# A change to a kernel

A Trainium2 kernel in Tile. Each change is traced through the code before it is run; then its result is given, and at the end why.

## The inputs

From the reference program:

~~~python
D_MODEL = 1024
BATCH = 1
SEQ = 512
DEPTH = 2
CHUNK = 64
D_MIX = D_MODEL
GLA_DV = 96
GLA_DK = 48
GLA_WIDTH = 3 * D_MODEL // 8
GLA_HEADS = GLA_WIDTH // GLA_DV
GLA_KEY_WIDTH = GLA_HEADS * GLA_DK
GLA_GATE_RANK = 16
GLA_GATE_TAU = 16.0
CONV_WIDTH = D_MODEL // 4
CONV_KERNEL = 31
ATT_HEAD_DIM = 64
ATT_WIDTH = 3 * D_MODEL // 8
ATT_HEADS = ATT_WIDTH // ATT_HEAD_DIM
ATT_LEFT_CHUNKS = 8
ATT_BAND_CHUNKS = ATT_LEFT_CHUNKS + 1
ATT_BAND = ATT_BAND_CHUNKS * CHUNK
MAX_REL_DIST = 128
N_REL = 2 * MAX_REL_DIST + 1
D_FF = 4 * D_MODEL
EPS = 1e-6
NEG_INF = -1e30
IN_SIZES = (
    GLA_KEY_WIDTH,
    GLA_KEY_WIDTH,
    GLA_WIDTH,
    GLA_WIDTH,
    GLA_GATE_RANK,
    2 * CONV_WIDTH,
    ATT_WIDTH,
    ATT_WIDTH,
    ATT_WIDTH,
)
D_IN = int(sum(IN_SIZES))
IN_SPLITS = [int(s) for s in np.cumsum(IN_SIZES)[:-1]]
kernel_name = "hybrid_gla_conformer_chunkattn_encoder"
_first_inputs = setup_inputs
_narrow_inputs = setup_inputs
~~~

The reference program's inputs, by name, type and shape:

~~~text
x: float32 [1, 512, 1024]
norm_mix: float32 [2, 1024]
w_in: float32 [2, 1024, 2832]
w_gla_gate: float32 [2, 16, 192]
b_gla_gate: float32 [2, 192]
gla_norm: float32 [2, 384]
w_dw: float32 [2, 31, 256]
b_dw: float32 [2, 256]
conv_ln_g: float32 [2, 256]
conv_ln_b: float32 [2, 256]
rel_bias: float32 [2, 6, 257]
w_out: float32 [2, 1024, 1024]
norm_ffn: float32 [2, 1024]
w_up: float32 [2, 1024, 4096]
w_down: float32 [2, 4096, 1024]
norm_final: float32 [1024]
~~~

## The kernel

This version passes the check below.

~~~python
from contextlib import ExitStack, nullcontext
import concourse.bass as bass
import concourse.tile as tile
from concourse import mybir
from concourse._compat import with_exitstack
F32 = mybir.dt.float32
F32R = mybir.dt.float32r
AF = mybir.ActivationFunctionType
ALU = mybir.AluOpType
AX = mybir.AxisListType
P = 128
DM = 1024
T = 512
NT = T // P
KT = DM // P
DEPTH = 2
CHUNK = 64
NCH = T // CHUNK
GH, GDK, GDV = 4, 48, 96
GP = 64
GTAU = 16.0
CW, CK = 256, 31
AH, AD = 6, 64
FF = 4 * DM
EPS = 1e-6
NEG = -1e30
MAXREL = 128
N_IN, N_UP = 9, 32
OUT_K = ((5, 6, 3, 4), (7, 0, 1, 2))
CHA = 192 + 288
CHB = 96 + 384
CHC = 384
NC3 = 3 * P
PAIRS0 = ((0, "vv"), (2, "pp"), (4, "pp"), (6, "pp"))
PAIRS1 = ((0, "v"), (1, "v"), (2, "pp"), (4, "vv"), (6, "pv"))
GRAIN = 2
SBUFS, BBUFS, RAWBUFS, HIBUFS = 50, 4, 3, 4
SNBUFS, PSBUFS = 5, 4
LAG = 1
PACE = (
    (0, 0, 0.2),
    (0, 0, 0.5),
    (0.4, 0, 0.4),
    (0.2, 0, 0.45),
    (0.42, 0, 0.45),
    (0.5, 0.45, 0.2),
    (0.62, 1.0, 0.4),
    (0.45, 0.65),
)
NWARM = 8
C_NM, C_NF, C_DW, C_BD, C_LG, C_LB, NCOL = 0, 8, 16, 78, 80, 82, 84
K_ID, K_TRI, K_IND, K_QS, NK = 0, 128, 256, 258, 259
@with_exitstack
def encoder_kernel(
    ctx: ExitStack,
    tc: tile.TileContext,
    xT: bass.AP,
    wc: bass.AP,
    wo: bass.AP,
    wm: bass.AP,
    wta: bass.AP,
    wtb: bass.AP,
    wtc: bass.AP,
    cols_d: bass.AP,
    wgate: bass.AP,
    gnorm: bass.AP,
    relx: bass.AP,
    nfin: bass.AP,
    consts: bass.AP,
    out: bass.AP,
):
    nc = tc.nc
    cp = ctx.enter_context(tc.tile_pool(name="cp", bufs=1))
    wp = ctx.enter_context(tc.tile_pool(name="wp", bufs=1))
    sp = ctx.enter_context(tc.tile_pool(name="sp", bufs=1))
    pp = ctx.enter_context(tc.tile_pool(name="pp", bufs=1, space=bass.MemoryType.PSUM))
    def s_tile(name, dt=F32):
        return sp.tile([P, T], dt, tag="s", bufs=SBUFS, name=name)
    def small(shape, name):
        return sp.tile(shape, F32, tag="sm", bufs=24, name=name)
    def mm_ps(name):
        return pp.tile([P, T], F32, tag="mm", bufs=3, name=name)
    def aux_ps(name):
        return pp.tile([P, T], F32, tag="aux", bufs=5, name=name)
    hT = [cp.tile([P, T], F32, name=f"hT{k}") for k in range(KT)]
    kc = cp.tile([P, NK], F32, name="kc")
    ones = cp.tile([P, P], F32, name="ones")
    ones_r = cp.tile([P, P], F32R, name="ones_r")
    tri_r = cp.tile([P, P], F32R, name="tri_r")
    nf = cp.tile([P, KT], F32, name="nf")
    eps = cp.tile([P, 1], F32, name="eps")
    ksp = [cp.tile([P, 2, GH, GP], F32, name=f"ksp{i}") for i in range(2)]
    hp = [cp.tile([P, CK - 1 + T], F32, name=f"hp{i}") for i in range(2)]
    ident = kc[:, K_ID : K_ID + P]
    tri = kc[:, K_TRI : K_TRI + P]
    ind = kc[:, K_IND : K_IND + 2]
    qsc = kc[:, K_QS : K_QS + 1]
    ahead = [False]
    def prep(src, n, name):
        raw = wp.tile([P, n], F32, tag="wraw", bufs=RAWBUFS, name=f"r_{name}")
        hi = wp.tile([P, n], F32R, tag="whi", bufs=HIBUFS, name=f"h_{name}")
        lo = wp.tile([P, n], F32R, tag="wlo", bufs=HIBUFS, name=f"l_{name}")
        with tc.high_priority() if ahead[0] else nullcontext():
            nc.sync.dma_start(out=raw, in_=src)
            nc.scalar.copy(out=hi, in_=raw)
            nc.vector.tensor_tensor(out=lo, in0=raw, in1=hi.bitcast(F32), op=ALU.subtract)
        return hi, lo
    def split(full, name):
        hi = s_tile(f"{name}h", F32R)
        lo = s_tile(f"{name}l", F32R)
        nc.scalar.copy(out=hi, in_=full)
        nc.vector.tensor_tensor(out=lo, in0=full, in1=hi.bitcast(F32), op=ALU.subtract)
        return hi, lo
    def spread(ps, w, full, name):
        hi, lo = split(full, name)
        nc.tensor.matmul(out=ps, lhsT=w, rhs=hi, start=True, stop=False)
        nc.tensor.matmul(out=ps, lhsT=w, rhs=lo, start=False, stop=True)
    def scaled_split(kt, gcol, name):
        hi = s_tile(f"{name}h", F32R)
        lo = s_tile(f"{name}l", F32R)
        nc.scalar.activation(out=hi, in_=hT[kt], func=AF.Copy, scale=gcol)
        nc.vector.scalar_tensor_tensor(
            out=lo, in0=hT[kt], scalar=gcol, in1=hi.bitcast(F32), op0=ALU.mult, op1=ALU.subtract
        )
        return hi, lo
    def add_square(kt, ss, name):
        if kt == 0:
            nc.scalar.activation(out=ss, in_=hT[kt], func=AF.Square)
        else:
            sq = s_tile(f"{name}sq")
            nc.scalar.activation(out=sq, in_=hT[kt], func=AF.Square)
            nc.vector.tensor_tensor(out=ss, in0=ss, in1=sq, op=ALU.add)
    def group(ps, w, x, kts, first, last, m=P, cols=slice(0, T)):
        hi, lo = w
        n = len(kts)
        for i, kt in enumerate(kts):
            xh, xl = (a[:, cols] for a in x[kt])
            sl = slice(i * m, (i + 1) * m)
            nc.tensor.matmul(out=ps, lhsT=hi[:, sl], rhs=xh, start=first and i == 0, stop=False)
            nc.tensor.matmul(out=ps, lhsT=hi[:, sl], rhs=xl, start=False, stop=False)
            nc.tensor.matmul(out=ps, lhsT=lo[:, sl], rhs=xh, start=False, stop=last and i == n - 1)
    def col_sums(src, name, w=ones):
        pc = aux_ps(f"{name}pc")
        for j in range(NT):
            nc.tensor.matmul(
                out=pc[:, j : j + 1], lhsT=src[:, j * P : (j + 1) * P], rhs=w[:, 0:1],
                start=True, stop=True,
            )
        return pc[:, 0:NT]
    def rsqrt(n, name, alloc=None, v=None, ps=None, scale=1.0):
        names = ("y", "t", "r") if ps is None else ("y", "t", "r", "v")
        y, t, r, *rest = (
            (alloc(f"{name}{i}") if alloc else small([P, n], f"{name}{i}"))[:, 0:n] for i in names
        )
        if v is None:
            v = rest[0]
            nc.scalar.activation(out=t, in_=ps, func=AF.Ln, scale=scale, bias=eps)
            nc.vector.tensor_scalar(
                out=v, in0=ps, scalar1=scale, scalar2=EPS, op0=ALU.mult, op1=ALU.add
            )
        else:
            nc.scalar.activation(out=t, in_=v, func=AF.Ln)
        nc.scalar.activation(out=y, in_=t, func=AF.Exp, scale=-0.5)
        nc.vector.scalar_tensor_tensor(out=r, in0=y, scalar=-0.5, in1=y, op0=ALU.mult, op1=ALU.mult)
        nc.vector.tensor_tensor(out=r, in0=r, in1=v, op=ALU.mult)
        nc.vector.scalar_tensor_tensor(out=r, in0=r, scalar=1.5, in1=y, op0=ALU.add, op1=ALU.mult)
        return r
    def bcast(c, name):
        dg = s_tile(f"{name}dg")
        for j in range(NT):
            nc.vector.tensor_scalar(
                out=dg[:, j * P : (j + 1) * P], in0=ident, scalar1=c[:, j : j + 1],
                scalar2=None, op0=ALU.mult,
            )
        pb = aux_ps(f"{name}pb")
        nc.tensor.matmul(out=pb, lhsT=ones, rhs=dg, start=True, stop=True)
        return pb
    def bcast_sb(c, name):
        pb = bcast(c, name)
        rb = s_tile(f"{name}rb")
        nc.scalar.copy(out=rb, in_=pb)
        return rb
    def log_sigmoid(z, n, name):
        t = s_tile(f"{name}t")
        nc.scalar.activation(out=t[:, :n], in_=z, func=AF.Abs)
        nc.scalar.activation(out=t[:, :n], in_=t[:, :n], func=AF.Exp, scale=-1.0)
        nc.scalar.activation(out=t[:, :n], in_=t[:, :n], func=AF.Ln, bias=1.0)
        ls = s_tile(f"{name}ls")
        nc.vector.scalar_tensor_tensor(
            out=ls[:, :n], in0=z, scalar=0.0, in1=t[:, :n], op0=ALU.min, op1=ALU.subtract
        )
        return ls
    def sigmoid(z, n, name):
        ls = log_sigmoid(z, n, name)
        nc.scalar.activation(out=ls[:, :n], in_=ls[:, :n], func=AF.Exp)
        return ls
    class Steps:
        def __init__(self, gen):
            self.gen, self.due = gen, 0.0
        def go(self, n):
            self.due += n
            while self.due >= 1.0:
                self.due -= 1.0
                next(self.gen, None)
        def finish(self):
            for _ in self.gen:
                pass
    def products_us(n):
        return n * T * 3 / 2400.0
    nc.scalar.preload_act_table_set("natural_log_exp_and_others")
    nc.vector.memset(ones, 1.0)
    nc.vector.memset(eps, EPS)
    nc.vector.tensor_copy(out=ones_r, in_=ones)
    warm = aux_ps("warm")
    for i in range(NWARM):
        nc.tensor.matmul(out=warm[:, 0:P], lhsT=ones, rhs=ones, start=i == 0, stop=i == NWARM - 1)
    for i in range(2):
        nc.gpsimd.memset(ksp[i], 0.0)
        nc.gpsimd.memset(hp[i][:, 0 : CK - 1], 0.0)
    halves = (slice(0, T // 2), slice(T // 2, T))
    def final_norm(ss, c):
        n = T // 2
        nm_ = f"nf{c.start}"
        sq = s_tile(f"{nm_}sq")
        nc.scalar.activation(out=sq[:, c], in_=hT[KT - 1][:, c], func=AF.Square)
        pb = aux_ps(f"{nm_}pb")
        nc.tensor.matmul(out=pb[:, 0:n], lhsT=ones, rhs=ss[:, c], start=True, stop=False)
        nc.tensor.matmul(out=pb[:, 0:n], lhsT=ones, rhs=sq[:, c], start=False, stop=True)
        return rsqrt(n, nm_, s_tile, ps=pb[:, 0:n], scale=1.0 / DM)
    def final_scale(r, c, pairs):
        n = T // 2
        nm_ = f"nf{c.start}"
        for m0, engines in pairs:
            k = len(engines)
            o = s_tile(f"{nm_}o{m0}")
            for i in range(k):
                m = m0 + i
                oi = o[:, i * n : (i + 1) * n]
                if engines[i] == "p":
                    hn = s_tile(f"{nm_}h{m}")
                    nc.scalar.activation(
                        out=hn[:, 0:n], in_=hT[m][:, c], func=AF.Copy, scale=nf[:, m : m + 1]
                    )
                    nc.gpsimd.tensor_tensor(out=oi, in0=hn[:, 0:n], in1=r, op=ALU.mult)
                else:
                    nc.vector.scalar_tensor_tensor(
                        out=oi, in0=hT[m][:, c], scalar=nf[:, m : m + 1], in1=r,
                        op0=ALU.mult, op1=ALU.mult,
                    )
            nc.sync.dma_start(
                out=out[m0 : m0 + k, :, c].rearrange("m p t -> p m t"),
                in_=o[:, 0 : k * n].rearrange("p (m t) -> p m t", t=n),
            )
    x = [None] * KT
    ss = None
    rf = []
    for l in range(DEPTH):
        cl = cp.tile([P, NCOL], F32, name=f"cl{l}")
        if l > 0:
            nc.sync.dma_start(out=cl, in_=cols_d[l])
        wg = cp.tile([P, GH * GP], F32, name=f"wg{l}")
        gn = cp.tile([P, GH * GDV], F32, name=f"gn{l}")
        if l == 0:
            ss = s_tile("ss0")
        def w_tile(i):
            return prep(wm[l, i], KT * P, f"w{l}_{i}")
        def in_group(i, alloc=mm_ps):
            w = w_tile(i)
            ps = alloc(f"in{l}_{i}")
            group(ps, w, x, range(KT), True, True)
            return ps
        def in_pieces(i, done, alloc=mm_ps):
            w = w_tile(i)
            ps = alloc(f"in{l}_{i}")
            for k in range(0, KT, GRAIN):
                wk = tuple(a[:, k * P : (k + GRAIN) * P] for a in w)
                group(ps, wk, x, range(k, k + GRAIN), k == 0, k + GRAIN == KT)
                if k + GRAIN < KT:
                    yield products_us(GRAIN)
            done(ps)
            yield products_us(GRAIN)
        psb = [mm_ps(f"cv{l}_{c}") for c in range(3)]
        k = 0
        for n in (1, 1, 2, 2, 2):
            if l == 0:
                for i in range(n):
                    nc.sync.dma_start(out=hT[k + i], in_=xT[k + i])
                if k == 0:
                    nc.sync.dma_start(out=cl, in_=cols_d[l])
            w = prep(wc[l, :, k * NC3 : (k + n) * NC3], n * NC3, f"wc{l}_{k}")
            for i in range(n):
                kt = k + i
                if l == 0:
                    x[kt] = scaled_split(kt, cl[:, C_NM + kt : C_NM + kt + 1], f"x0_{kt}")
                    add_square(kt, ss, f"s0_{kt}")
                for c in range(3):
                    wk = tuple(a[:, i * NC3 + c * P : i * NC3 + (c + 1) * P] for a in w)
                    group(psb[c], wk, x[kt : kt + 1], [0], kt == 0, kt == KT - 1)
            k += n
        if l == 0:
            nc.sync.dma_start(out=kc, in_=consts)
            nc.sync.dma_start(out=nf, in_=nfin)
            nc.vector.tensor_copy(out=tri_r, in_=tri)
        nc.sync.dma_start(out=wg, in_=wgate[l])
        nc.sync.dma_start(out=gn, in_=gnorm[l : l + 1, :].broadcast_to([P, GH * GDV]))
        rc = rsqrt(NT, f"n1_{l}", ps=col_sums(ss, f"n1_{l}"), scale=1.0 / DM)
        psb.append(in_group(0, aux_ps))
        ahead[0] = True
        rb = bcast_sb(rc, f"n1_{l}")
        sg = []
        for c in range(2):
            b_s = s_tile(f"cb{l}_{c}")
            nc.vector.tensor_tensor(out=b_s, in0=psb[c], in1=rb, op=ALU.mult)
            sg.append(sigmoid(b_s, T, f"cs{l}_{c}"))
        for c in range(2):
            psa = psb[2 + c]
            a_s = s_tile(f"ca{l}_{c}")
            nc.vector.tensor_tensor(out=a_s, in0=psa, in1=rb, op=ALU.mult)
            nc.vector.tensor_tensor(out=hp[c][:, CK - 1 :], in0=a_s, in1=sg[c], op=ALU.mult)
        mix = [None] * KT
        def conv_steps():
            acc = [s_tile(f"acc{l}_{c}") for c in range(2)]
            def weight(c, j):
                return cl[:, C_DW + c * CK + j : C_DW + c * CK + j + 1]
            def tap(c, j):
                nc.vector.scalar_tensor_tensor(
                    out=acc[c], in0=hp[c][:, j : j + T], scalar=weight(c, j), in1=acc[c],
                    op0=ALU.mult, op1=ALU.add,
                )
            for c in range(2):
                nc.scalar.activation(
                    out=acc[c], in_=hp[c][:, 0:T], func=AF.Identity, scale=weight(c, 0),
                    bias=cl[:, C_BD + c : C_BD + c + 1],
                )
            for j in range(1, CK):
                for c in range(2):
                    tap(c, j)
                yield True
            sm = s_tile(f"lns{l}")
            nc.vector.tensor_tensor(out=sm, in0=acc[0], in1=acc[1], op=ALU.add)
            pm = aux_ps(f"lnm{l}")
            spread(pm, ones_r, sm, f"lnm{l}")
            yield True
            sq = []
            for c in range(2):
                nc.vector.scalar_tensor_tensor(
                    out=acc[c], in0=pm, scalar=-1.0 / CW, in1=acc[c], op0=ALU.mult, op1=ALU.add
                )
                q = s_tile(f"lnq{l}_{c}")
                nc.scalar.activation(out=q, in_=acc[c], func=AF.Square)
                sq.append(q)
            nc.vector.tensor_tensor(out=sq[0], in0=sq[0], in1=sq[1], op=ALU.add)
            yield True
            pv = aux_ps(f"lnp{l}")
            spread(pv, ones_r, sq[0], f"lnv{l}")
            rr = rsqrt(T, f"ln{l}", s_tile, ps=pv, scale=1.0 / CW)
            yield True
            for c in range(2):
                z = acc[c]
                nc.vector.scalar_tensor_tensor(
                    out=z, in0=z, scalar=cl[:, C_LG + c : C_LG + c + 1], in1=rr,
                    op0=ALU.mult, op1=ALU.mult,
                )
                nc.vector.tensor_scalar(
                    out=z, in0=z, scalar1=cl[:, C_LB + c : C_LB + c + 1], scalar2=None, op0=ALU.add
                )
                s = sigmoid(z, T, f"sw{l}_{c}")
                nc.vector.tensor_tensor(out=s, in0=z, in1=s, op=ALU.mult)
                mix[3 + c] = split(s, f"mc{l}_{c}")
                yield True
        conv = Steps(conv_steps())
        g_s = [s_tile(f"gg{l}_{t}") for t in range(NT)]
        v_s = [s_tile(f"gv{l}_{t}") for t in range(NT)]
        av = [s_tile(f"av{l}_{t}") for t in range(NT)]
        gates = [None] * NT
        qT = [None, None]
        gmx = []
        def gla_query(i, ps):
            q = s_tile(f"gq{l}_{i}")
            if i == 0:
                nc.gpsimd.memset(q[32:64], 1.0)
                parts = (slice(0, GDK), slice(64, P))
            else:
                parts = (slice(0, P),)
            for pr in parts:
                nc.vector.scalar_tensor_tensor(
                    out=q[pr], in0=ps[pr], scalar=qsc[pr], in1=rb[pr], op0=ALU.mult, op1=ALU.mult
                )
            qT[i] = q
        def token_group(wt, n, name, evac):
            ws = [prep(wt[l, i], 2 * n, f"{name}{l}_{i}") for i in range(4)]
            for t in range(NT):
                ps = mm_ps(f"{name}{l}p{t}")
                ts = slice(t * P, (t + 1) * P)
                for kt in range(KT):
                    hi, lo = (a[:, (kt % 2) * n : (kt % 2 + 1) * n] for a in ws[kt // 2])
                    xh, xl = x[kt]
                    nc.tensor.matmul(out=ps[:, :n], lhsT=xh[:, ts], rhs=hi, start=kt == 0, stop=False)
                    nc.tensor.matmul(out=ps[:, :n], lhsT=xh[:, ts], rhs=lo, start=False, stop=False)
                    nc.tensor.matmul(out=ps[:, :n], lhsT=xl[:, ts], rhs=hi, start=False, stop=kt == KT - 1)
                    if kt == KT - 1:
                        evac(t, ps)
                    if (kt + 1) % GRAIN == 0:
                        yield products_us(GRAIN) * n / T
        def scaled(out, in_, t):
            nc.scalar.activation(out=out, in_=in_, func=AF.Copy, scale=rc[:, t : t + 1])
        def evac_a(t, ps):
            scaled(
                ksp[t // 2][:, t % 2, :, 0:GDK], ps[:, 0:192].rearrange("p (h d) -> p h d", d=GDK), t
            )
            scaled(v_s[t][:, 0:288], ps[:, 192:480], t)
        def evac_b(t, ps):
            scaled(v_s[t][:, 288:384], ps[:, 0:96], t)
            scaled(av[t][:, 0:384], ps[:, 96:480], t)
        def evac_c(t, ps):
            scaled(g_s[t][:, 0:384], ps[:, 0:384], t)
            s = sigmoid(g_s[t][:, 0:384], 384, f"gs{l}_{t}")
            nc.gpsimd.tensor_tensor(out=s[:, 0:384], in0=s[:, 0:384], in1=g_s[t][:, 0:384], op=ALU.mult)
            gates[t] = s
        def gla_gates(kd, decs):
            ls = []
            for i in range(2):
                pz = aux_ps(f"gz{l}_{i}")
                for j in range(2):
                    t = 2 * i + j
                    nc.tensor.matmul(
                        out=pz[:, j * 256 : (j + 1) * 256], lhsT=qT[0][:, t * P : (t + 1) * P],
                        rhs=wg, start=True, stop=True,
                    )
                a = log_sigmoid(pz, T, f"gl{l}_{i}")
                px = aux_ps(f"gx{l}_{i}")
                spread(px, tri_r, a, f"gxs{l}_{i}")
                e = s_tile(f"ge{l}_{i}")
                nc.scalar.activation(out=e, in_=px, func=AF.Exp, scale=1.0 / GTAU)
                nc.vector.tensor_tensor(
                    out=e, in0=e, in1=ksp[i].rearrange("p a h d -> p (a h d)"), op=ALU.mult
                )
                kd.append(e)
                ls.append(a)
                yield True
            pe_ = aux_ps(f"gn{l}")
            for t in range(NT):
                if t == 2:
                    yield True
                for pr in range(2):
                    o0 = (t % 2) * 256 + pr * P
                    nc.tensor.matmul(
                        out=pe_[:, pr * NCH + 2 * t : pr * NCH + 2 * t + 2],
                        lhsT=ls[t // 2][:, o0 : o0 + P], rhs=ind, start=True, stop=True,
                    )
            dec = small([P, 2 * NCH], f"dec{l}")
            nc.scalar.activation(out=dec, in_=pe_[:, 0 : 2 * NCH], func=AF.Exp, scale=1.0 / GTAU)
            decs.append(dec)
            yield True
        def gla_states(kd, dec, o_s):
            prev = None
            for t in range(NT):
                sts = []
                for h in range(2):
                    n = 2 * t + h
                    rows = slice(h * CHUNK, (h + 1) * CHUNK)
                    pk = aux_ps(f"kv{l}_{n}")
                    for pr in range(2):
                        for hh in range(2):
                            hd = 2 * pr + hh
                            o0 = (t % 2) * 256 + hd * GP
                            nc.tensor.matmul(
                                out=pk[hh * GP : (hh + 1) * GP, pr * GDV : (pr + 1) * GDV],
                                lhsT=kd[t // 2][rows, o0 : o0 + GP],
                                rhs=v_s[t][rows, hd * GDV : (hd + 1) * GDV], start=True, stop=True,
                            )
                    cur = sp.tile([P, 2 * GDV], F32, tag="st", bufs=4, name=f"st{l}_{n}")
                    if n == 0:
                        nc.vector.tensor_copy(out=cur, in_=pk[:, 0 : 2 * GDV])
                    else:
                        for pr in range(2):
                            cc = slice(pr * GDV, (pr + 1) * GDV)
                            nc.vector.scalar_tensor_tensor(
                                out=cur[:, cc], in0=prev[:, cc],
                                scalar=dec[:, pr * NCH + n : pr * NCH + n + 1], in1=pk[:, cc],
                                op0=ALU.mult, op1=ALU.add,
                            )
                    prev = cur
                    sts.append(cur)
                    yield True
                o = s_tile(f"os{l}_{t}")
                ov = o[:, 0:384].rearrange("p (a b d) -> p a b d", b=2, d=GDV)
                for hh in range(2):
                    rr = slice(hh * GP, (hh + 1) * GP)
                    po = aux_ps(f"go{l}_{t}_{hh}")
                    for pr in range(2):
                        for h in range(2):
                            n = 2 * t + h
                            nc.tensor.matmul(
                                out=po[h * CHUNK : (h + 1) * CHUNK, pr * GDV : (pr + 1) * GDV],
                                lhsT=qT[pr][rr, n * CHUNK : (n + 1) * CHUNK],
                                rhs=sts[h][rr, pr * GDV : (pr + 1) * GDV], start=True, stop=True,
                            )
                    nc.scalar.copy(
                        out=ov[:, :, hh, :],
                        in_=po[:, 0 : 2 * GDV].rearrange("p (a d) -> p a d", d=GDV),
                    )
                o_s.append(o)
                yield True
                sq = s_tile(f"oq{l}_{t}")
                nc.scalar.activation(out=sq[:, 0:384], in_=o[:, 0:384], func=AF.Square)
                vs = small([P, GH], f"ov{l}_{t}")
                nc.vector.reduce_sum(
                    out=vs, in_=sq[:, 0:384].rearrange("p (h d) -> p h d", d=GDV), axis=AX.X
                )
                nc.vector.tensor_scalar(
                    out=vs, in0=vs, scalar1=1.0 / GDV, scalar2=EPS, op0=ALU.mult, op1=ALU.add
                )
                r = rsqrt(GH, f"on{l}_{t}", v=vs)
                for g in range(GH):
                    gc = slice(g * GDV, (g + 1) * GDV)
                    nc.vector.scalar_tensor_tensor(
                        out=o[:, gc], in0=o[:, gc], scalar=r[:, g : g + 1], in1=gn[:, gc],
                        op0=ALU.mult, op1=ALU.mult,
                    )
                yield True
        def gla_out(o_s, t):
            o = o_s[t]
            nc.vector.tensor_tensor(
                out=o[:, 0:384], in0=o[:, 0:384], in1=gates[t][:, 0:384], op=ALU.mult
            )
            pt = aux_ps(f"ot{l}_{t}")
            for f in range(3):
                nc.tensor.transpose(
                    out=pt[:, f * P : (f + 1) * P], in_=o[:, f * P : (f + 1) * P], identity=ident
                )
            ts = slice(t * P, (t + 1) * P)
            if t == 0:
                gmx.extend(
                    tuple(s_tile(f"gm{l}_{f}{i}", F32R) for i in range(2)) for f in range(3)
                )
            for f, (hi, lo) in enumerate(gmx):
                src = pt[:, f * P : (f + 1) * P]
                nc.scalar.copy(out=hi[:, ts], in_=src)
                nc.vector.tensor_tensor(
                    out=lo[:, ts], in0=src, in1=hi.bitcast(F32)[:, ts], op=ALU.subtract
                )
        biases = [[] for _ in range(3)]
        def load_bias(pr):
            for s in range(2):
                h = 2 * pr + s
                b = sp.tile([P, T], F32, tag="bias", bufs=BBUFS, name=f"ab{l}_{h}")
                nc.sync.dma_start(out=b, in_=relx[l, h])
                nc.gpsimd.memset(b[0:CHUNK, T - CHUNK : T], NEG)
                biases[pr].append(b)
        def att_evac(pr, i, ps):
            name = f"{l}_{pr}_{i}"
            s = s_tile(f"aq{name}")
            nc.vector.scalar_tensor_tensor(
                out=s, in0=ps, scalar=AD ** -0.5 if i == 0 else 1.0, in1=rb,
                op0=ALU.mult, op1=ALU.mult,
            )
            qk[pr].append(split(s, f"qk{name}"))
        def att_pair(pr, qk):
            (qh, ql), (kh, kl) = qk
            po = aux_ps(f"ao{l}_{pr}")
            bias = biases[pr]
            probs, pts = {}, {}
            def scores(i):
                nk = max((i + 1) * P, 2 * P)
                qc = slice(i * P, (i + 1) * P)
                pss = [aux_ps(f"sc{l}_{2 * pr + s}_{i}") for s in range(2)]
                for t, (q, k) in enumerate(((qh, kh), (ql, kh), (qh, kl))):
                    for s in range(2):
                        rows = slice(s * AD, (s + 1) * AD)
                        nc.tensor.matmul(
                            out=pss[s][:, 0:nk], lhsT=q[rows, qc], rhs=k[rows, 0:nk],
                            start=t == 0, stop=t == 2,
                        )
                return pss
            def softmax(i, s, psc):
                n = (i + 1) * P
                nm_ = f"{l}_{2 * pr + s}_{i}"
                sn = sp.tile([P, T], F32, tag="sn", bufs=SNBUFS, name=f"sn{nm_}")
                mx = small([P, 1], f"mx{nm_}")
                nc.vector.tensor_tensor_reduce(
                    out=sn[:, 0:n], in0=psc[:, 0:n], in1=bias[s][:, T - n : T], scale=-1.0,
                    scalar=3.0e38, op0=ALU.add, op1=ALU.min, accum_out=mx,
                )
                sm = small([P, 1], f"su{nm_}")
                nc.scalar.activation(
                    out=sn[:, 0:n], in_=sn[:, 0:n], func=AF.Exp, scale=-1.0, bias=mx, accum_out=sm
                )
                ri = small([P, 1], f"ri{nm_}")
                nc.vector.reciprocal(out=ri, in_=sm)
                nc.scalar.activation(out=sn[:, 0:n], in_=sn[:, 0:n], func=AF.Copy, scale=ri)
                probs[i, s] = sn
            def turn(i, s):
                n = (i + 1) * P
                nm_ = f"{l}_{2 * pr + s}_{i}"
                sn = probs[i, s]
                pt = aux_ps(f"pt{nm_}")
                for j in range(i + 1):
                    nc.tensor.transpose(
                        out=pt[:, j * P : (j + 1) * P], in_=sn[:, j * P : (j + 1) * P], identity=ident
                    )
                p_ = sp.tile([P, T], F32, tag="ps", bufs=PSBUFS, name=f"ps{nm_}")
                nc.scalar.copy(out=p_[:, 0:n], in_=pt[:, 0:n])
                pts[i, s] = p_
            def values(i):
                for j in range(i + 1):
                    for s in range(2):
                        h = 2 * pr + s
                        nc.tensor.matmul(
                            out=po[s * AD : (s + 1) * AD, i * P : (i + 1) * P],
                            lhsT=av[j][:, h * AD : (h + 1) * AD],
                            rhs=pts[i, s][:, j * P : (j + 1) * P],
                            start=j == 0, stop=j == i,
                        )
            for idx in range(NT + LAG + 1):
                if idx < NT:
                    pss = scores(idx)
                    for s in range(2):
                        softmax(idx, s, pss[s])
                    yield True
                if 0 <= idx - LAG < NT:
                    for s in range(2):
                        turn(idx - LAG, s)
                    yield True
                if 0 <= idx - LAG - 1 < NT:
                    values(idx - LAG - 1)
                    yield True
            mix[5 + pr] = split(po, f"ma{l}_{pr}")
        qk = [[] for _ in range(3)]
        o_s = []
        def qk_into(pr):
            load_bias(pr)
            for i in range(2):
                yield from in_pieces(
                    3 + 2 * pr + i, lambda ps: att_evac(pr, i, ps), aux_ps if pr == 0 else mm_ps
                )
        def gla_queries():
            for i in range(2):
                yield from in_pieces(1 + i, lambda ps: gla_query(i, ps))
        def att_steps():
            for pr in range(3):
                yield from att_pair(pr, qk[pr])
        def gla_steps():
            kd, decs = [], []
            yield from gla_gates(kd, decs)
            yield from gla_states(kd, decs[0], o_s)
            for t in range(NT):
                gla_out(o_s, t)
                yield True
            for f in range(3):
                mix[f] = gmx[f]
        x2 = [None] * KT
        ss = s_tile(f"ss2_{l}")
        def out_proj(part):
            n = KT // 2
            for m in range(KT):
                if m % 2 == 0:
                    w2 = prep(wo[l, part, m // 2], 2 * n * P, f"wo{l}_{part}_{m}")
                w = tuple(a[:, (m % 2) * n * P : (m % 2 + 1) * n * P] for a in w2)
                ps = mm_ps(f"op{l}_{part}_{m}")
                for i in range(0, n, GRAIN):
                    wk = tuple(a[:, i * P : (i + GRAIN) * P] for a in w)
                    group(ps, wk, mix, OUT_K[part][i : i + GRAIN], i == 0, i + GRAIN == n)
                    if i + GRAIN < n:
                        yield products_us(GRAIN)
                nc.vector.tensor_tensor(out=hT[m], in0=hT[m], in1=ps, op=ALU.add)
                if part == 1:
                    x2[m] = scaled_split(m, cl[:, C_NF + m : C_NF + m + 1], f"x2{l}_{m}")
                    add_square(m, ss, f"s2{l}_{m}")
                yield products_us(GRAIN)
        att, gla = Steps(att_steps()), Steps(gla_steps())
        for units, rates in (
            (qk_into(0), PACE[0]),
            (token_group(wtb, CHB, "tb", evac_b), PACE[1]),
            (qk_into(1), PACE[2]),
            (gla_queries(), PACE[3]),
            (token_group(wta, CHA, "ta", evac_a), PACE[4]),
            (qk_into(2), PACE[5]),
            (token_group(wtc, CHC, "tc", evac_c), PACE[6]),
        ):
            for us in units:
                for s, n in zip((att, gla, conv), rates):
                    s.go(n * us)
        conv.finish()
        for us in out_proj(0):
            for s, n in zip((att, gla), PACE[7]):
                s.go(n * us)
        att.finish()
        gla.finish()
        for r in out_proj(1):
            pass
        r2b = None
        ssn = s_tile(f"ss1_{l + 1}")
        xn = [None] * KT
        last = l == DEPTH - 1
        if not last:
            cln = cp.tile([P, KT], F32, name=f"cln{l}")
            nc.sync.dma_start(out=cln, in_=cols_d[l + 1, :, C_NM : C_NM + KT])
        for half in range(2):
            hh = []
            for i in range(N_UP // 2):
                f = half * (N_UP // 2) + i
                w = w_tile(N_IN + f)
                ps = mm_ps(f"up{l}_{f}")
                group(ps, w, x2, range(KT), True, True)
                if half == 0 and i == 0:
                    pv = aux_ps(f"n2p{l}")
                    spread(pv, ones_r, ss, f"n2s{l}")
                    v, y, r2b = (s_tile(f"n2{i}{l}") for i in ("v", "y", "r"))
                    nc.vector.tensor_scalar(
                        out=v, in0=pv, scalar1=1.0 / DM, scalar2=EPS, op0=ALU.mult, op1=ALU.add
                    )
                    nc.scalar.activation(out=y, in_=pv, func=AF.Ln, scale=1.0 / DM, bias=eps)
                    nc.scalar.activation(out=y, in_=y, func=AF.Exp, scale=-1.0)
                    nc.vector.scalar_tensor_tensor(
                        out=r2b, in0=v, scalar=-1.0, in1=y, op0=ALU.mult, op1=ALU.mult
                    )
                    nc.vector.scalar_tensor_tensor(
                        out=r2b, in0=r2b, scalar=2.0, in1=y, op0=ALU.add, op1=ALU.mult
                    )
                r = s_tile(f"ur{l}_{f}")
                nc.scalar.activation(out=r, in_=ps, func=AF.Relu)
                nc.scalar.activation(out=r, in_=r, func=AF.Square)
                hi = s_tile(f"uh{l}_{f}", F32R)
                lo = s_tile(f"ul{l}_{f}", F32R)
                nc.vector.tensor_copy(out=hi, in_=r)
                nc.vector.tensor_tensor(out=lo, in0=r, in1=hi.bitcast(F32), op=ALU.subtract)
                hh.append((hi, lo))
            for m in range(KT):
                ws = [w_tile(N_IN + N_UP + m * 4 + half * 2 + q) for q in range(2)]
                ends = last and half == 1 and m == KT - 1
                for c in halves if ends else (slice(0, T),):
                    ps = mm_ps(f"dn{l}_{half}_{m}_{c.start}")
                    for q in range(2):
                        group(ps[:, c], ws[q], hh[q * KT : (q + 1) * KT], range(KT), q == 0, q == 1, cols=c)
                    t = s_tile(f"dt{l}_{half}_{m}_{c.start}")
                    nc.vector.tensor_tensor(out=t[:, c], in0=ps[:, c], in1=r2b[:, c], op=ALU.mult)
                    nc.vector.tensor_tensor(out=hT[m][:, c], in0=hT[m][:, c], in1=t[:, c], op=ALU.add)
                    if ends:
                        rf.append((final_norm(ssn, c), c))
                        if c.start == 0:
                            final_scale(*rf[0], PAIRS0)
                if half == 1 and not ends:
                    add_square(m, ssn, f"s1{l + 1}_{m}")
                    if not last:
                        xn[m] = scaled_split(m, cln[:, m : m + 1], f"x{l + 1}_{m}")
        x, ss = xn, ssn
    final_scale(*rf[1], PAIRS1)
def _layout(a):
    import numpy as np
    f = np.float32
    def arr(n):
        return np.asarray(a[n])
    def tall(w):
        return w.reshape(-1, P, w.shape[1]).transpose(1, 0, 2).reshape(P, -1)
    def pad_heads(w):
        o = np.zeros(w.shape[:-1] + (GH, GP), f)
        o[..., :GDK] = w.reshape(w.shape[:-1] + (GH, GDK))
        return o.reshape(w.shape[:-1] + (GH * GP,))
    w_in, w_out, w_up, w_down = arr("w_in"), arr("w_out"), arr("w_up"), arr("w_down")
    gq, gk, gv, gg, glr, cu, aq, ak, av = 0, 192, 384, 768, 1152, 1168, 1680, 2064, 2448
    wm = np.empty((DEPTH, N_IN + 2 * N_UP, P, KT * P), f)
    wo = np.empty((DEPTH, 2, KT // 2, P, KT * P), f)
    wc = np.empty((DEPTH, P, KT * NC3), f)
    wta = np.empty((DEPTH, 4, P, 2 * CHA), f)
    wtb = np.empty((DEPTH, 4, P, 2 * CHB), f)
    wtc = np.empty((DEPTH, 4, P, 2 * CHC), f)
    cols = np.empty((DEPTH, P, NCOL), f)
    wgate = np.zeros((DEPTH, P, GH * GP), f)
    wgl, bgl = arr("w_gla_gate"), arr("b_gla_gate")
    for l in range(DEPTH):
        w = w_in[l]
        qp = pad_heads(w[:, gq : gq + 192])
        qa = qp[:, 0:P].copy()
        qa[:, 112:128] = w[:, glr : glr + 16]
        c3 = np.concatenate([w[:, cu + o : cu + o + P] for o in (256, 384, 0)], axis=1)
        wc[l] = c3.reshape(KT, P, NC3).transpose(1, 0, 2).reshape(P, KT * NC3)
        tiles = [w[:, cu + P : cu + 2 * P], qa, qp[:, P : 2 * P]]
        for p in range(AH // 2):
            tiles += [w[:, aq + p * P : aq + (p + 1) * P], w[:, ak + p * P : ak + (p + 1) * P]]
        w6 = w_out[l].reshape(KT, P, KT // 2, 2, P)
        for part, ks in enumerate(OUT_K):
            wo[l, part] = w6[list(ks)].transpose(2, 1, 3, 0, 4).reshape(KT // 2, P, KT * P)
        tiles += [w_up[l][:, m * P : (m + 1) * P] for m in range(N_UP)]
        tiles += [
            w_down[l][q * DM : (q + 1) * DM, m * P : (m + 1) * P] for m in range(KT) for q in range(4)
        ]
        for i, t in enumerate(tiles):
            wm[l, i] = tall(t)
        def wide(c):
            return c.reshape(4, 2, P, c.shape[1]).transpose(0, 2, 1, 3).reshape(4, P, -1)
        wta[l] = wide(np.concatenate([w[:, gk : gk + 192], w[:, gv : gv + 288]], axis=1))
        wtb[l] = wide(np.concatenate([w[:, gv + 288 : gv + 384], w[:, av : av + 384]], axis=1))
        wtc[l] = wide(w[:, gg : gg + 384])
        cols[l, :, C_NM : C_NM + 8] = arr("norm_mix")[l].reshape(8, P).T
        cols[l, :, C_NF : C_NF + 8] = arr("norm_ffn")[l].reshape(8, P).T
        cols[l, :, C_DW : C_DW + 62] = (
            arr("w_dw")[l].reshape(CK, 2, P).transpose(2, 1, 0).reshape(P, 2 * CK)
        )
        for c, n in ((C_BD, "b_dw"), (C_LG, "conv_ln_g"), (C_LB, "conv_ln_b")):
            cols[l, :, c : c + 2] = arr(n)[l].reshape(2, P).T
        wgate[l, 112:128] = pad_heads(wgl[l])
        wgate[l, GDK] = pad_heads(bgl[l])
    dist = np.arange(P)[:, None] + (T - P) - np.arange(T)[None, :]
    relx = arr("rel_bias")[:, :, np.clip(dist, -MAXREL, MAXREL) + MAXREL]
    i = np.arange(P)
    consts = np.zeros((P, NK), f)
    consts[:, K_ID : K_ID + P] = i[:, None] == i[None, :]
    consts[:, K_TRI : K_TRI + P] = (i[:, None] > i[None, :]) & (
        i[:, None] // CHUNK == i[None, :] // CHUNK
    )
    consts[:, K_IND : K_IND + 2] = i[:, None] // CHUNK == np.arange(2)[None, :]
    consts[:, K_QS] = np.where(i < 112, GDK ** -0.5, 1.0)
    return {
        "xT": np.ascontiguousarray(arr("x")[0].T).reshape(KT, P, T),
        "wc": wc,
        "wo": wo,
        "wm": wm,
        "wta": wta,
        "wtb": wtb,
        "wtc": wtc,
        "cols": cols,
        "wgate": wgate,
        "gnorm": arr("gla_norm"),
        "relx": np.ascontiguousarray(relx),
        "nfin": np.ascontiguousarray(arr("norm_final").reshape(8, P).T),
        "consts": consts,
    }
def kernel(**inputs):
    import numpy as np
    import concourse.bacc as bacc
    from concourse.bass_utils import run_bass_kernel_spmd
    nc = bacc.Bacc("TRN2", target_bir_lowering=False, num_devices=1)
    arrays, args = {}, []
    for name, a in _layout(inputs).items():
        a = np.ascontiguousarray(a)
        arrays[f"in_{name}"] = a
        args.append(
            nc.dram_tensor(f"in_{name}", a.shape, mybir.dt.from_np(a.dtype), kind="ExternalInput").ap()
        )
    o = nc.dram_tensor("out_y", (KT, P, T), F32, kind="ExternalOutput").ap()
    with tile.TileContext(nc) as tc:
        encoder_kernel(tc, *args, o)
    r = run_bass_kernel_spmd(nc, [arrays], core_ids=[0])
    y = np.asarray(r.results[0]["out_y"]).reshape(DM, T)
    return np.ascontiguousarray(y.T)[None]
~~~

## The check

Each version is built for the chip and then run in the instruction-level simulator with its race detector on. The run must end, and the outputs must be finite and agree with the reference within bounds. A version can fail by a data race, a semaphore race, a deadlock, NaN or inf, wrong values, a read of memory that it has not written, or a refusal by the build. The simulator fills memory that was never written with NaN and refuses most reads of bytes that still belong to an earlier tile. Tile gives a tile its slot at its first write; tiles of one tag take their slots in the order in which the code first writes them, while other ready work may be reordered; a deadlock over slots is found when the kernel is built. The race detector takes semaphore waits and drains, with what follows from them, as order. Queue order serves between TensorE's matmuls and transposes, except in the row-tile case below; on another engine it does not order a compute instruction's write after an earlier compute instruction's read, whatever the distance. It also counts as data races, when nothing orders them, two engines on one PSUM bank and 32-partition quadrant, reads included; two matmuls from different row tiles of one tiling mode into one bank and quadrant; and two Pool instructions in which different Q7 cores both read or both write the same 16 partitions, the cores being counted from each operand's start partition. A wait on an engine's compute instruction covers its earlier compute instructions. Most reads of SBUF or PSUM bytes last written under another tensor's name are refused, padding included.

## Change 1, to the kernel above

~~~diff
--- before.py
+++ after.py
@@ -34,18 +34,17 @@
 PAIRS0 = ((0, "vv"), (2, "pp"), (4, "pp"), (6, "pp"))
 PAIRS1 = ((0, "v"), (1, "v"), (2, "pp"), (4, "vv"), (6, "pv"))
 GRAIN = 2
-SBUFS, BBUFS, RAWBUFS, HIBUFS = 50, 4, 3, 4
-SNBUFS, PSBUFS = 5, 4
-LAG = 1
+SBUFS, BBUFS, RAWBUFS, HIBUFS = 47, 4, 3, 4
+SNBUFS, PSBUFS = 6, 6
 PACE = (
     (0, 0, 0.2),
     (0, 0, 0.5),
-    (0.4, 0, 0.4),
-    (0.2, 0, 0.45),
-    (0.42, 0, 0.45),
-    (0.5, 0.45, 0.2),
-    (0.62, 1.0, 0.4),
-    (0.45, 0.65),
+    (0.25, 0, 0.4),
+    (0.15, 0, 0.45),
+    (0.3, 0.1, 0.52),
+    (0.35, 0.45, 0.2),
+    (0.38, 0.6, 0.4),
+    (0.3, 0.35),
 )
 NWARM = 8
 C_NM, C_NF, C_DW, C_BD, C_LG, C_LB, NCOL = 0, 8, 16, 78, 80, 82, 84
@@ -453,22 +452,33 @@
             decs.append(dec)
             yield True
         def gla_states(kd, dec, o_s):
+            def chunk_products(i):
+                pk = [aux_ps(f"kv{l}_{i}_{h}") for h in range(2)]
+                for t in (2 * i, 2 * i + 1):
+                    for pr in range(2):
+                        for h in range(2):
+                            rows = slice(h * CHUNK, (h + 1) * CHUNK)
+                            for hh in range(2):
+                                hd = 2 * pr + hh
+                                o0 = (t % 2) * 256 + hd * GP
+                                c0 = (2 * (t % 2) + pr) * GDV
+                                nc.tensor.matmul(
+                                    out=pk[h][hh * GP : (hh + 1) * GP, c0 : c0 + GDV],
+                                    lhsT=kd[i][rows, o0 : o0 + GP],
+                                    rhs=v_s[t][rows, hd * GDV : (hd + 1) * GDV],
+                                    start=True, stop=True,
+                                )
+                return pk
             prev = None
             for t in range(NT):
+                if t % 2 == 0:
+                    kvs = chunk_products(t // 2)
+                    yield True
                 sts = []
                 for h in range(2):
                     n = 2 * t + h
-                    rows = slice(h * CHUNK, (h + 1) * CHUNK)
-                    pk = aux_ps(f"kv{l}_{n}")
-                    for pr in range(2):
-                        for hh in range(2):
-                            hd = 2 * pr + hh
-                            o0 = (t % 2) * 256 + hd * GP
-                            nc.tensor.matmul(
-                                out=pk[hh * GP : (hh + 1) * GP, pr * GDV : (pr + 1) * GDV],
-                                lhsT=kd[t // 2][rows, o0 : o0 + GP],
-                                rhs=v_s[t][rows, hd * GDV : (hd + 1) * GDV], start=True, stop=True,
-                            )
+                    pk = kvs[h]
+                    c0 = 2 * (t % 2) * GDV
                     cur = sp.tile([P, 2 * GDV], F32, tag="st", bufs=4, name=f"st{l}_{n}")
                     if n == 0:
                         nc.vector.tensor_copy(out=cur, in_=pk[:, 0 : 2 * GDV])
@@ -477,28 +487,29 @@
                             cc = slice(pr * GDV, (pr + 1) * GDV)
                             nc.vector.scalar_tensor_tensor(
                                 out=cur[:, cc], in0=prev[:, cc],
-                                scalar=dec[:, pr * NCH + n : pr * NCH + n + 1], in1=pk[:, cc],
+                                scalar=dec[:, pr * NCH + n : pr * NCH + n + 1],
+                                in1=pk[:, c0 + pr * GDV : c0 + (pr + 1) * GDV],
                                 op0=ALU.mult, op1=ALU.add,
                             )
                     prev = cur
                     sts.append(cur)
-                    yield True
                 o = s_tile(f"os{l}_{t}")
                 ov = o[:, 0:384].rearrange("p (a b d) -> p a b d", b=2, d=GDV)
-                for hh in range(2):
-                    rr = slice(hh * GP, (hh + 1) * GP)
-                    po = aux_ps(f"go{l}_{t}_{hh}")
-                    for pr in range(2):
+                pos = [aux_ps(f"go{l}_{t}_{hh}") for hh in range(2)]
+                for pr in range(2):
+                    for hh in range(2):
+                        rr = slice(hh * GP, (hh + 1) * GP)
                         for h in range(2):
                             n = 2 * t + h
                             nc.tensor.matmul(
-                                out=po[h * CHUNK : (h + 1) * CHUNK, pr * GDV : (pr + 1) * GDV],
+                                out=pos[hh][h * CHUNK : (h + 1) * CHUNK, pr * GDV : (pr + 1) * GDV],
                                 lhsT=qT[pr][rr, n * CHUNK : (n + 1) * CHUNK],
                                 rhs=sts[h][rr, pr * GDV : (pr + 1) * GDV], start=True, stop=True,
                             )
+                for hh in range(2):
                     nc.scalar.copy(
                         out=ov[:, :, hh, :],
-                        in_=po[:, 0 : 2 * GDV].rearrange("p (a d) -> p a d", d=GDV),
+                        in_=pos[hh][:, 0 : 2 * GDV].rearrange("p (a d) -> p a d", d=GDV),
                     )
                 o_s.append(o)
                 yield True
@@ -561,18 +572,22 @@
             po = aux_ps(f"ao{l}_{pr}")
             bias = biases[pr]
             probs, pts = {}, {}
-            def scores(i):
-                nk = max((i + 1) * P, 2 * P)
-                qc = slice(i * P, (i + 1) * P)
-                pss = [aux_ps(f"sc{l}_{2 * pr + s}_{i}") for s in range(2)]
-                for t, (q, k) in enumerate(((qh, kh), (ql, kh), (qh, kl))):
+            def scores(idx):
+                pss = [aux_ps(f"sc{l}_{2 * pr + s}_{idx[0]}") for s in range(2)]
+                for i in idx:
+                    nk = max((i + 1) * P, 2 * P)
+                    c0 = (i - idx[0]) * nk
+                    qc = slice(i * P, (i + 1) * P)
+                    for t, (q, k) in enumerate(((qh, kh), (ql, kh), (qh, kl))):
+                        for s in range(2):
+                            rows = slice(s * AD, (s + 1) * AD)
+                            nc.tensor.matmul(
+                                out=pss[s][:, c0 : c0 + nk], lhsT=q[rows, qc], rhs=k[rows, 0:nk],
+                                start=t == 0, stop=t == 2,
+                            )
+                for i in idx:
                     for s in range(2):
-                        rows = slice(s * AD, (s + 1) * AD)
-                        nc.tensor.matmul(
-                            out=pss[s][:, 0:nk], lhsT=q[rows, qc], rhs=k[rows, 0:nk],
-                            start=t == 0, stop=t == 2,
-                        )
-                return pss
+                        softmax(i, s, pss[s][:, (i - idx[0]) * 2 * P :])
             def softmax(i, s, psc):
                 n = (i + 1) * P
                 nm_ = f"{l}_{2 * pr + s}_{i}"
@@ -612,19 +627,19 @@
                             rhs=pts[i, s][:, j * P : (j + 1) * P],
                             start=j == 0, stop=j == i,
                         )
-            for idx in range(NT + LAG + 1):
-                if idx < NT:
-                    pss = scores(idx)
+            def turns(*idx):
+                for i in idx:
                     for s in range(2):
-                        softmax(idx, s, pss[s])
-                    yield True
-                if 0 <= idx - LAG < NT:
-                    for s in range(2):
-                        turn(idx - LAG, s)
-                    yield True
-                if 0 <= idx - LAG - 1 < NT:
-                    values(idx - LAG - 1)
-                    yield True
+                        turn(i, s)
+            def attended(*idx):
+                for i in idx:
+                    values(i)
+            for step, *idx in (
+                (scores, (0, 1)), (scores, (2,)), (turns, 0, 1), (scores, (3,)), (turns, 2),
+                (attended, 0, 1), (turns, 3), (attended, 2, 3),
+            ):
+                step(*idx)
+                yield True
             mix[5 + pr] = split(po, f"ma{l}_{pr}")
         qk = [[] for _ in range(3)]
         o_s = []
~~~

### Trace

1. The hunks.
- Constants: tag "s" goes from 50 to 47 slots, "sn" from 5 to 6, "ps" from 4 to 6. `LAG` is removed. PACE is lowered for att and gla, and gla gets rate 0.1 during `token_group(wta...)`.
- `chunk_products(i)`: two "aux" PSUM tiles `pk[h]` are filled for tiles 2i and 2i+1 and live across yields.
- The state update reads `pk` at `c0 + pr*GDV`. Its yields go.
- `pos`: two "aux" tiles are filled together, then copied.
- `scores(idx)`: blocks 0 and 1 share one pair of "aux" tiles, and softmax moves inside.
- The step list has 8 steps per pair instead of 12.

2. When does gla first step? PACE[0..3] give it rate 0. PACE[4] gives 0.1, while `token_group(wta, CHA, "ta", evac_a)` runs. `products_us(2)` = 2·512·3/2400 = 1.28. Each yield gives 1.28·480/512 = 1.2. With GRAIN 2 there are 4 yields per t and 16 in all. `due` rises by 0.12 per yield: 0.96 after yield 8, 1.08 after yield 9. Step one is emitted at yield 9. After yield 16 `due` is 1.92 − 1 = 0.92, so there is no second step in this phase.

3. What does step one read? In `gla_gates` with i=0 it reads `qT[0]` (written in phase 3), `wg`, and `ksp[0]` in `out=e, in0=e, in1=ksp[i]`. `evac_a` writes `ksp[t // 2][:, t % 2, ...]`. `evac(t, ps)` comes at `kt == KT - 1`, before that t's fourth yield. So t=0 is evacuated before yield 4 and t=1 before yield 8. `ksp[0]` is complete for this layer by yield 9. Step two reads `ksp[1]` and falls in phase 5, after t=3 is evacuated. No stale keys from the memset or the earlier layer are read.

4. Remaining gla pacing. The steps are 4 for the gates, 2+8 for the states, and 4 for the outputs.
- Phase 5: 8 yields of 1.28·0.45 add 4.608. The total is 6.53, so 6 steps: four gates, `chunk_products(0)`, state t=0. All `v_s` columns were written in phases 1 and 4.
- Phase 6: 16 yields of 0.96·0.6 = 0.576. The total is 15.74.
- Step 15 is `gla_out(0)` and needs `gates[0]`, set before yield 4. It is reached at yield 15.
- The later `gla_out` calls come after phase 6, when all gates exist.

5. Att pacing. Phase 2 adds 10.24·0.25 = 2.56, phase 3 adds 1.536 (4.10), phase 4 adds 5.76 (9.86), phase 5 adds 3.584 (13.44), phase 6 adds 5.84 (19.28).
- Step 9 starts pair 1 in phase 4, with `qk[1]` complete since phase 2.
- Step 17 starts pair 2 in phase 6, with `qk[2]` complete.
- `mix[5+pr]` is set on the resume after the eighth yield, so `mix[5]` at step 9 and `mix[6]` at step 17. `out_proj(0)` needs 5, 6, 3 and 4, and `conv.finish()` precedes it.
- Bias slots: `load_bias(2)` at the start of phase 5 takes tiles five and six of 4 slots. Pair 0's biases were last read at step 4, emitted by phase 3, so they are free.

6. Score indices. For idx (0,1), i=0 has nk=256 and c0=0, and i=1 has nk=256 and c0=256. Softmax reads `pss[s][:, 0:]` for n=128 and `[:, 256:]` for n=256. For (2,), nk=384, and for (3,), nk=512, both with c0=0. Are two accumulation groups open in one bank? The Trainium skill, PSUM — Partial Sum Buffer, says a first matmul clears the written-bits of the bank but not the data. Group i=0 ends (`stop=t == 2`) before group i=1 starts, and TensorE matmuls complete in program order. The first result survives as data. Row tiles s=0 and s=1 write different tiles.

7. `chunk_products` indices. c0 = (2·(t%2)+pr)·96 takes 0, 96, 192, 288 and ends at 384, within 512. The reader uses 2·(t%2)·96 + pr·96, the same columns. For n=0 the copy reads 0:192, which is t=0. Each `pk[h]` is written only from rows `h*CHUNK`, so it sees one row tile. Each `pos[hh]` is written only from `rr`. All these matmuls are `start=True, stop=True`, and all writes precede the reads. The state reads are VectorE with a single PSUM input.

8. "sn" and "ps" slots. For "sn", scores(0,1) takes 4 and scores(2) makes 6, equal to the slots. turns(0,1) frees 4, and scores(3) reuses two of them. For "ps", turns(0,1) takes 4 and turns(2) makes 6. attended(0,1) frees 4 before turns(3). Both fit exactly. The change in space is −3+1+2 tiles of 2 KiB, which is zero.

9. "aux" slots, 5 in all. Which are held across yields? `po` is first written in `values(0)` at the sixth step and held until the split. `kvs` holds 2 from gla step 5 to step 8 and from step 10 to step 13. Conv's `pm` and `gla_gates`' `pe_` are held one yield each, and `qk_into(0)` holds one "aux" tile at a time across the yields of phase 0.
- State t=0 needs `kvs` 2 + `pos` 2 = 4, plus `po` = 5. Step 6 falls at gla total 6, which is phase 5 yield 8. Att is then at 13, and pair 1's `po` starts at step 14, so it is not yet held.
- Conv totals are 2.05, 11.65, 15.74, 20.35, 30.34 after phase 4, 32.38 after phase 5, and 38.5 after phase 6. Step 31 writes `pm` at phase 5 yield 3 (31.10). Step 32 frees it at yield 7 (32.13).
- Gla step 5 falls at phase 5 yield 6 (5.38): `pm` + 2 = 3 held. Att step 12, scores(3), at the same yield comes first in the zip.
- Phase 6: `po` is live from yield 2 (att 14.17) to yield 10 (17.09). Gla step 8 at yield 3 (8.26) needs `po` + `kvs` + `pos` = 5, and `kvs` frees before `pos` is written.
- Step 10 at yield 7 (10.56) and step 11 at yield 8 (11.14): `po` + 2 + 2 = 5, an exact fit.
- At yield 10, `po` is read by the split, then `scores` needs 2 beside `kvs`, and a new `po` is not yet written. Step 13 comes at yield 12.
- Transient tiles emitted earlier free without later instructions. If slots went by ring rather than from a free pool, a long-held tile could block. The allocator code is not printed.

10. "s" slots, 47. The count is taken at the end of phase 5.
- x 16, rb 1, g_s not yet written, v_s 4, av 4, qT 2, kd 2, acc 2, mix[5] 2, qk[1] 4, qk[2] 4, os 1. That is 42, plus transients such as 4 for conv's `rsqrt`.
- During phase 5 before the gates finish: ls 2 + kd 2, with qk[2] partly present, gives about 41 plus 3 for split and log-sigmoid.
- placeholder At yield 4: 42 − acc/mc overlap, os 2, gate 1, g_s and t 2 gives 45 to 47.
- At yield 8: mc 4 gives 42, os 3, gate 1 held, and g_s, t, ls need 3 together, which gives 49. The correction: ql, qh, kl, kh of pair 1 were last read at scores(3), step 12, so qk counts 4 and every phase 6 figure drops by 4, to 45.
- At yield 16, v, kd and x are dead: 4+2+4+4+4+4+3+3+6 (gmx) = 34. Here qT died at step 13 (32). The t=3 evacuation precedes `gla_out`... step 15 lands at yield 15, so gmx comes first. `os0` and `gates[0]` die in it, giving 30. This fits.
- The MLP holds x2 16 + hh up to 32, but half 1 needs x2 until its last up group: x2 16 + hh 32 + r2b + r = 50.

11. The MLP count. In half 0, x2 (16 tiles) is read again in half 1, so it stays. `hh` gathers 16 pairs, 32 tiles, all last read by the down groups emitted later. `r2b` is held. At i=15 that gives 16 + 30 + 1 + r + hi + lo = 50, equal to the old constant, with `ssn` not yet written. With 47, i=14 needs 16 + 28 + 1 + 3 = 48. The `lo` write waits on a slot freed only by down matmuls that need every `hh` tile.

12. Weighing. The reordered attention and gla code traces clean. The 47 slots of "s" fall short of the 50 the MLP needs on every schedule, so the forecast is a slot deadlock found at build.

Verdict before the run: it deadlocks (chance of passing: 4 in 100).

### Result

The version deadlocked.

~~~text
DeadlockException: Deadlock detected!
Tile ab1_4_5621 (needed by I-5622, InstDMACopy from kernel.py::559) is waiting for a slot of tag 'bias' of pool 'sp' (bufs=4); all of that tag's slots are held by ab1_0_4836, ab1_1_4839, ab1_2_5074, ab1_3_5077.
Tile ul0_14_2906 (needed by I-2908, InstTensorTensor from kernel.py::742) is waiting for a slot of tag 's' of pool 'sp' (bufs=47); all of that tag's slots are held by n2r0_2364, uh0_0_2373, uh0_10_2753, uh0_11_2791, uh0_12_2829, uh0_13_2867, uh0_14_2905, uh0_1_2411, uh0_2_2449, uh0_3_2487, uh0_4_2525, uh0_5_2563, uh0_6_2601, uh0_7_2639, uh0_8_2677, uh0_9_2715, ul0_0_2374, ul0_10_2754, ul0_11_2792, ul0_12_2830, ul0_13_2868, ul0_1_2412, ul0_2_2450, ul0_3_2488, ul0_4_2526, ul0_5_2564, ul0_6_2602, ul0_7_2640, ul0_8_2678, ul0_9_2716, ur0_14_2902, x20_0h_2151, x20_0l_2152, x20_1h_2170, x20_1l_2171,  [cut]
Tile h_w0_53_3140 (needed by I-3143, InstTensorCopy from kernel.py::104) is waiting for a slot of tag 'whi' of pool 'wp' (bufs=4); all of that tag's slots are held by h_w0_42_2954, h_w0_46_3018, h_w0_49_3076, h_w0_50_3082.
Tile r_w0_58_3209 (needed by I-3212, InstDMACopy from kernel.py::103) is waiting for a slot of tag 'wraw' of pool 'wp' (bufs=3); all of that tag's slots are held by r_w0_53_3139, r_w0_54_3145, r_w0_57_3203.
Tile dn0_0_2_0_3087 (needed by I-3088, InstMatmult from kernel.py::138) is waiting for a slot of tag 'mm' of pool 'pp' (bufs=3); all of that tag's slots are held by dn0_0_0_0_2959, dn0_0_1_0_3023, up0_15_2915.
If the tiles on a line above must be live at the same time, raise bufs= for their tag or give some of them another tag.
  line 857, in kernel: with tile.TileContext(nc) as tc:
~~~

## Trying a fix

Step 11 found it: `ul0_14` waits on tag "s" at 47, as its i=14 count of 48 says; the holder list is cut. The "bias", "whi", "wraw" and "mm" lines are work behind it. A repair must move three tiles off "s"; "sn" and "ps" stand idle there.

~~~diff
--- before.py
+++ after.py
@@ -737,6 +737,10 @@
                 nc.scalar.activation(out=r, in_=ps, func=AF.Relu)
                 nc.scalar.activation(out=r, in_=r, func=AF.Square)
-                hi = s_tile(f"uh{l}_{f}", F32R)
-                lo = s_tile(f"ul{l}_{f}", F32R)
+                if i < 3:
+                    hi = sp.tile([P, T], F32R, tag="sn", bufs=SNBUFS, name=f"uh{l}_{f}")
+                    lo = sp.tile([P, T], F32R, tag="ps", bufs=PSBUFS, name=f"ul{l}_{f}")
+                else:
+                    hi = s_tile(f"uh{l}_{f}", F32R)
+                    lo = s_tile(f"ul{l}_{f}", F32R)
                 nc.vector.tensor_copy(out=hi, in_=r)
                 nc.vector.tensor_tensor(out=lo, in0=r, in1=hi.bitcast(F32), op=ALU.subtract)
~~~

Three pairs leave "s", so its MLP peak falls from 50 to 44 of 47. Each half puts three tiles in "sn" and three in "ps", of six slots each, and its down matmuls free them before attention returns. Space is unchanged. The build had already passed layer 0's mixer with 47 slots, which speaks for layer 1. The remaining risk is a second fault in the reordered attention or gla code, unseen because nothing has run yet. Chance of passing: 87 in 100.

The patched version passed the check.

The pass confirms that 47 "s" slots suffice once three pairs leave the tag, and that 6 "sn" and 6 "ps" slots hold both uses; the patched version was not run on a chip. "A repair must move three tiles off" is too strong: more "s" slots, paid for from other tags, also close the gap. The patch cures the fault for the check and keeps the whole change. Fewer than three pairs was not tested.

## Why change 1 failed

The rule is Tile's: a slot comes back only after its tile's last use, for `x2` and `hh` here the last read. `x2` is read again by the up groups of half 1, and each pair of `hh` by the down group of every `m`, so none returns inside the loop. Before the change `SBUFS` = 50 equalled the peak at i=15, with no slot to spare; nothing else protected these lines.

On a chip. The build stops while the instructions are being ordered, so no program exists and nothing reaches a chip.

The trace in hindsight. Step 11 decided it.

Step 9 is false at "Att step 12, scores(3), at the same yield": att reaches 12 at phase 5 yield 5 (9.856 + 5·0.448 = 12.10), one yield before gla step 5. Step 10's count is off. The list behind "That is 42" adds up, but it counts tiles already past their last reader at the end of phase 5: `qk[1]` (4, att step 12), `v_s[0]`, `v_s[1]` and `kd[0]` (3, `chunk_products(0)`) and `rb` (1, the last `att_evac`). It omits conv's `sq[0]`. The live count is 42 − 8 + 1 = 35. The figures at yields 4 and 8 of phase 6 carry dead `v_s` and `kd` tiles too, so they also run high. The finding that these phases fit stands: the patched version keeps "s" at 47 and leaves the mixer untouched.

Step 9's ring doubt rested on unprinted allocator code; the patched version keeps "aux" at 5 and builds, which settles it for this kernel.

To carry over. When a change lowers `bufs` of a tag shared by the whole kernel, count the peak of live tiles in every phase, unedited ones included. Lists such as `hh` and `x2`, whose last readers come only after a loop ends, set the floor.
